# Sum of squares for the gated norm moved wholly onto GpSimd, and the wait that starts the post-norm gain multiply on VectorE

A Trainium2 kernel in raw Bass, reviewed for correctness before it was run.

## The reference

~~~python
import jax, jax.numpy as jnp
from jax import lax
import numpy as np
D_MODEL = 1024
BATCH = 1
SEQ = 512
DEPTH = 2
CHUNK = 64
N_MIXERS = 2
EPS = 1e-6
SSD_EXPAND = 2
SSD_D_INNER = SSD_EXPAND * D_MODEL
SSD_HEAD_DIM = 64
SSD_N_HEADS = SSD_D_INNER // SSD_HEAD_DIM
SSD_N_GROUPS = 8
SSD_HEADS_PER_GROUP = SSD_N_HEADS // SSD_N_GROUPS
SSD_D_STATE = 128
SSD_CONV_W = 4
SSD_BC_DIM = SSD_N_GROUPS * SSD_D_STATE
SSD_CONV_DIM = SSD_D_INNER + 2 * SSD_BC_DIM
SSD_IN_DIM = SSD_D_INNER + SSD_CONV_DIM + SSD_N_HEADS
SC_WIDTH = D_MODEL
SC_CONV_W = 3
FFN_HIDDEN = 2816
FFN_CONV_W = 3
N_SSD_LAYERS = (DEPTH + 1) // 2
N_SC_LAYERS = DEPTH // 2
kernel_name = "hybrid_ssd_shortconv_convffn_sandwich"
def rms_norm(x, g):
    xf = x.astype(jnp.float32)
    y = xf * lax.rsqrt(jnp.mean(xf * xf, axis=-1, keepdims=True) + EPS)
    return (y * g.astype(jnp.float32)).astype(x.dtype)
def causal_dwconv(x, w, b=None):
    k = w.shape[0]
    length = x.shape[1]
    xp = jnp.pad(x, ((0, 0), (k - 1, 0), (0, 0)))
    out = xp[:, 0:length] * w[0]
    for t in range(1, k):
        out = out + xp[:, t:t + length] * w[t]
    if b is not None:
        out = out + b
    return out
def ssd_scan(x, dt, a_head, b_in, c_in):
    bsz, length, h, p = x.shape
    g, n = b_in.shape[2], b_in.shape[3]
    r = h // g
    nc = length // CHUNK
    xf = (x.astype(jnp.float32) * dt[..., None]).reshape(bsz, nc, CHUNK, g, r, p)
    a = (dt * a_head).reshape(bsz, nc, CHUNK, g, r)
    a = jnp.moveaxis(a, 2, -1)
    a_cs = jnp.cumsum(a, axis=-1)
    bc = b_in.astype(jnp.float32).reshape(bsz, nc, CHUNK, g, n)
    cc = c_in.astype(jnp.float32).reshape(bsz, nc, CHUNK, g, n)
    seg = a_cs[..., :, None] - a_cs[..., None, :]
    tri = jnp.tril(jnp.ones((CHUNK, CHUNK), dtype=bool))
    lmat = jnp.exp(jnp.where(tri, seg, -jnp.inf))
    cb = jnp.einsum("bclgn,bcsgn->bcgls", cc, bc)
    y_diag = jnp.einsum("bcgls,bcgrls,bcsgrp->bclgrp", cb, lmat, xf)
    decay_states = jnp.exp(a_cs[..., -1:] - a_cs)
    states = jnp.einsum("bclgn,bcgrl,bclgrp->bcgrpn", bc, decay_states, xf)
    chunk_decay = jnp.exp(a_cs[..., -1])
    def step(s, inp):
        st, dec = inp
        return s * dec[..., None, None] + st, s
    init = jnp.zeros((bsz, g, r, p, n), jnp.float32)
    _, prev = lax.scan(step, init, (jnp.moveaxis(states, 1, 0), jnp.moveaxis(chunk_decay, 1, 0)))
    prev = jnp.moveaxis(prev, 0, 1)
    y_off = jnp.einsum("bclgn,bcgrpn,bcgrl->bclgrp", cc, prev, jnp.exp(a_cs))
    return (y_diag + y_off).reshape(bsz, length, h, p)
def ssd_mixer(h, w_in, conv_w, conv_b, dt_bias, a_log, d_skip, norm_w, w_out):
    bsz, length, _ = h.shape
    zxbcdt = h @ w_in
    z = zxbcdt[..., :SSD_D_INNER]
    xbc = zxbcdt[..., SSD_D_INNER:SSD_D_INNER + SSD_CONV_DIM]
    dt_raw = zxbcdt[..., SSD_D_INNER + SSD_CONV_DIM:]
    xbc = jax.nn.silu(causal_dwconv(xbc, conv_w, conv_b))
    xs = xbc[..., :SSD_D_INNER].reshape(bsz, length, SSD_N_HEADS, SSD_HEAD_DIM)
    bs = xbc[..., SSD_D_INNER:SSD_D_INNER + SSD_BC_DIM].reshape(bsz, length, SSD_N_GROUPS, SSD_D_STATE)
    cs = xbc[..., SSD_D_INNER + SSD_BC_DIM:].reshape(bsz, length, SSD_N_GROUPS, SSD_D_STATE)
    dt = jax.nn.softplus(dt_raw.astype(jnp.float32) + dt_bias.astype(jnp.float32))
    a_head = -jnp.exp(a_log.astype(jnp.float32))
    y = ssd_scan(xs, dt, a_head, bs, cs)
    y = y + xs.astype(jnp.float32) * d_skip.astype(jnp.float32)[:, None]
    y = y.reshape(bsz, length, SSD_D_INNER).astype(h.dtype)
    y = rms_norm(y * jax.nn.silu(z), norm_w)
    return y @ w_out
def shortconv_mixer(h, w_in, conv_w, w_out):
    bcv = h @ w_in
    gb = bcv[..., :SC_WIDTH]
    gc = bcv[..., SC_WIDTH:2 * SC_WIDTH]
    v = bcv[..., 2 * SC_WIDTH:]
    u = causal_dwconv(gc * v, conv_w)
    return (gb * u) @ w_out
def conv_ffn(h, w_up, conv_w, conv_b, w_down):
    up = h @ w_up
    gate = causal_dwconv(up[..., :FFN_HIDDEN], conv_w, conv_b)
    val = up[..., FFN_HIDDEN:]
    return (jax.nn.silu(gate) * val) @ w_down
def setup_inputs(seed: int = 0) -> dict:
    key = jax.random.key(seed)
    ks = jax.random.split(key, 20)
    f32 = jnp.float32
    nrm = lambda k, shape, s: jax.random.normal(k, shape, f32) * s
    x = jax.random.normal(ks[0], (BATCH, SEQ, D_MODEL), f32)
    gains = lambda k: 1.0 + nrm(k, (DEPTH, D_MODEL), 0.02)
    dt0 = jnp.exp(jax.random.uniform(ks[8], (N_SSD_LAYERS, SSD_N_HEADS), f32,
                                     np.float32(np.log(1e-3)), np.float32(np.log(1e-1))))
    return {
        "x": x,
        "mix_pre_g": gains(ks[1]),
        "mix_post_g": gains(ks[2]),
        "ffn_pre_g": gains(ks[3]),
        "ffn_post_g": gains(ks[4]),
        "ssd_w_in": nrm(ks[5], (N_SSD_LAYERS, D_MODEL, SSD_IN_DIM), D_MODEL ** -0.5),
        "ssd_conv_w": nrm(ks[6], (N_SSD_LAYERS, SSD_CONV_W, SSD_CONV_DIM), SSD_CONV_W ** -0.5),
        "ssd_conv_b": nrm(ks[7], (N_SSD_LAYERS, SSD_CONV_DIM), 0.01),
        "ssd_dt_bias": dt0 + jnp.log(-jnp.expm1(-dt0)),
        "ssd_A_log": jnp.log(jax.random.uniform(ks[9], (N_SSD_LAYERS, SSD_N_HEADS), f32, 1.0, 16.0)),
        "ssd_D": 1.0 + nrm(ks[10], (N_SSD_LAYERS, SSD_N_HEADS), 0.1),
        "ssd_norm_w": 1.0 + nrm(ks[11], (N_SSD_LAYERS, SSD_D_INNER), 0.02),
        "ssd_w_out": nrm(ks[12], (N_SSD_LAYERS, SSD_D_INNER, D_MODEL), SSD_D_INNER ** -0.5),
        "sc_w_in": nrm(ks[13], (N_SC_LAYERS, D_MODEL, 3 * SC_WIDTH), D_MODEL ** -0.5),
        "sc_conv_w": nrm(ks[14], (N_SC_LAYERS, SC_CONV_W, SC_WIDTH), SC_CONV_W ** -0.5),
        "sc_w_out": nrm(ks[15], (N_SC_LAYERS, SC_WIDTH, D_MODEL), SC_WIDTH ** -0.5),
        "ffn_w_up": nrm(ks[16], (DEPTH, D_MODEL, 2 * FFN_HIDDEN), D_MODEL ** -0.5),
        "ffn_conv_w": nrm(ks[17], (DEPTH, FFN_CONV_W, FFN_HIDDEN), FFN_CONV_W ** -0.5),
        "ffn_conv_b": nrm(ks[18], (DEPTH, FFN_HIDDEN), 0.01),
        "ffn_w_down": nrm(ks[19], (DEPTH, FFN_HIDDEN, D_MODEL), FFN_HIDDEN ** -0.5),
    }
def reference(x, mix_pre_g, mix_post_g, ffn_pre_g, ffn_post_g,
              ssd_w_in, ssd_conv_w, ssd_conv_b, ssd_dt_bias, ssd_A_log, ssd_D,
              ssd_norm_w, ssd_w_out, sc_w_in, sc_conv_w, sc_w_out,
              ffn_w_up, ffn_conv_w, ffn_conv_b, ffn_w_down):
    for i in range(DEPTH):
        j = i // N_MIXERS
        h = rms_norm(x, mix_pre_g[i])
        if i % N_MIXERS == 0:
            m = ssd_mixer(h, ssd_w_in[j], ssd_conv_w[j], ssd_conv_b[j], ssd_dt_bias[j],
                          ssd_A_log[j], ssd_D[j], ssd_norm_w[j], ssd_w_out[j])
        else:
            m = shortconv_mixer(h, sc_w_in[j], sc_conv_w[j], sc_w_out[j])
        x = x + rms_norm(m, mix_post_g[i])
        f = conv_ffn(rms_norm(x, ffn_pre_g[i]), ffn_w_up[i], ffn_conv_w[i], ffn_conv_b[i], ffn_w_down[i])
        x = x + rms_norm(f, ffn_post_g[i])
    return x
_drawn_inputs = setup_inputs
def setup_inputs(seed=0):
    import zlib
    import numpy as np
    out = dict(_drawn_inputs(seed))
    spreads = {}
    factors = {'ffn_post_g': 3.155, 'ssd_conv_b': 3.454, 'ffn_conv_b': 6.286}
    for name, (base, spread) in spreads.items():
        noise = np.random.default_rng([zlib.crc32(name.encode()), seed]).standard_normal(out[name].shape)
        drawn = base * np.exp(spread * noise) if base else spread * noise
        out[name] = __import__('jax').numpy.asarray(drawn.astype(out[name].dtype))
    for name, factor in factors.items():
        out[name] = (out[name] * factor).astype(out[name].dtype)
    return out
~~~

## The kernel before

This version passed the check below.

Parts that the change does not touch are left out, as marked.

~~~python
from contextlib import ExitStack
import concourse.bass as bass
from concourse import mybir
F32 = mybir.dt.float32
F32R = mybir.dt.float32r
ALU = mybir.AluOpType
ACT = mybir.ActivationFunctionType
P = 128
EPS = 1e-6
KT = 8
def build(nc, x, mix_pre_g, mix_post_g, ffn_pre_g, ffn_post_g, ssd_w_in, ssd_conv_w, ssd_conv_b,
          ssd_dt_bias, ssd_A_log, ssd_D, ssd_norm_w, ssd_w_out, sc_w_in, sc_conv_w, sc_w_out,
          ffn_w_up, ffn_conv_w, ffn_conv_b, ffn_w_down, out):
    _, T, D = x.shape
    C = T // P
    DT = D // P
    DEPTH = mix_pre_g.shape[0]
    INNER = ssd_norm_w.shape[1]
    IT = INNER // P
    HEADS = ssd_D.shape[1]
    GROUPS = 8
    HG = HEADS // GROUPS
    XG = IT // GROUPS
    HX = HG // XG
    HD = P // HX
    STATE = P
    SSD_CW = ssd_conv_w.shape[1]
    CONV_T = ssd_conv_w.shape[2] // P
    W = sc_conv_w.shape[2]
    WT = W // P
    HIDDEN = ffn_conv_b.shape[1]
    FT = HIDDEN // P
    CW = ffn_conv_w.shape[1]
    LATER = T - P
    EXPS = 3 + XG * HX
    HALF_D = D // 2
# ... lines 37 to 41 left out
    GAINS = CONV_T
    def col_gain(which, layer, k):
        return 1, GAINS + which * DEPTH * DT + layer * DT + k
    NORM_W = GAINS + 2 * DEPTH * DT
    MIX_PRE, FFN_PRE = range(2)
# ... lines 47 to 54 left out
    PAGES = {
# ... lines 56 to 63 left out
    ROWS = {n: max(at + s.shape[0] for at, s in page) for n, page in PAGES.items()}
    N_PAGE1 = len(PAGES[1])
    N_PARAM = sum(len(page) for page in PAGES.values())
# ... lines 67 to 69 left out
    AT_X, AT_B = INNER, 2 * INNER
    AT_C = AT_B + GROUPS * STATE
    AT_DT = AT_C + GROUPS * STATE
# ... lines 73 to 76 left out
    SOURCES = []
# ... lines 78 to 81 left out
    U_OUT = len(SOURCES)
    SOURCES += [flat(ssd_w_out[0], k) for k in range(IT)]
    U_UP, U_DOWN = [0, 0], [0, 0]
    for layer in range(DEPTH):
        if layer == 1:
            U_SC = len(SOURCES)
            SOURCES += [tall(w_sc, part * W + i * P) for i in range(WT) for part in (1, 2, 0)]
            U_SCO = len(SOURCES)
# ... lines 90 to 94 left out
    U_END = len(SOURCES)
    GU = 6
    SLOTS = 5
# ... lines 98 to 108 left out
    LAST = 4
# ... lines 110 to 115 left out
    UP_BANKS = [(6, 7, 0, 1), (0, 1, 2, 3)]
    SC_BANKS = (2, 3, 4, 5, 6, 7)
    AHEAD = 3
    LAG = 2
    acs_dram = nc.dram_tensor("acs_dram", [HEADS, T], F32, kind="Internal").ap()
    ctx = ExitStack()
    with ctx:
        def sb(name, shape, dt=F32, stack=ctx):
            return stack.enter_context(nc.sbuf_tensor(name, shape, dt))
        def sem(name):
            return ctx.enter_context(nc.semaphore(name))
        bank = [ctx.enter_context(nc.psum_tensor(f"bank{n}", [P, 512], F32)) for n in range(8)]
# ... lines 128 to 144 left out
        with ExitStack() as ssd:
# ... lines 146 to 155 left out
            z_act = sb("z_act", [P, XG, T], stack=ssd)
            square, total = sb("square", [P, 2, T], stack=ssd), sb("total", [P, T], stack=ssd)
            few = sb("few", [P, P], stack=ssd)
            decay, c_decay = (few[:, n * HG * C:n * HG * C + HG * (C - 1)].rearrange("p (h c) -> p h c", h=HG) for n in range(2))
            d_col = few[:, 2 * HG * C:2 * HG * C + IT]
            acs_tok, dt_tok = sb("acs_tok", [P, C, HEADS], stack=ssd), sb("dt_tok", [P, C, HEADS], stack=ssd)
            with ExitStack() as late:
                y_hi, y_lo = sb("y_hi", [P, IT, T], F32R, late), sb("y_lo", [P, IT, T], F32R, late)
            with ExitStack() as start:
                xn_tok = sb("xn_tok", [P, C, D], stack=start)
# ... lines 166 to 189 left out
        acs_stored, acs_landed, g_landed, out_stored = (sem(n) for n in ("acs_stored", "acs_landed", "g_landed", "out_stored"))
        w_hi_done, w_lo_done, unit_done = sem("w_hi_done"), sem("w_lo_done"), sem("unit_done")
        consts_done, x_squared, r_tok_root, r_tok_done = (sem(n) for n in ("consts_done", "x_squared", "r_tok_root", "r_tok_done"))
        xn_ready, xn_turned, page1_turned, pages_turned, par1_done, par_done = (
# ... lines 194 to 203 left out
        y_mm, y_step, y_hi_done, y_lo_done = (sem(n) for n in ("y_mm", "y_step", "y_hi_done", "y_lo_done"))
        squared, summed, y_sum_mm, q_done = (sem(n) for n in ("squared", "summed", "y_sum_mm", "q_done"))
        proj_done, sq_done, rest_done, root_done, scaled_done, r_post_done, x_done = (
            sem(n) for n in ("proj_done", "sq_done", "rest_done", "root_done", "scaled_done", "r_post_done", "x_done"))
        x_sq_done, x_turned, hi_done, lo_done = (sem(n) for n in ("x_sq_done", "x_turned", "hi_done", "lo_done"))
        pre_root, pre_done, row_mm, row_done, row2_done = (sem(n) for n in ("pre_root", "pre_done", "row_mm", "row_done", "row2_done"))
# ... lines 210 to 214 left out
        GROUP_BANKS = (6, 7, 0, 1, 0, 1)
        block = ctx.enter_context(nc.Block())
        @block.sync
        def _(sp):
            def load(u):
# ... lines 220 to 222 left out
                dst = w_raw[:, u % 2, :]
                sp.dma_start(dst.rearrange(view, n=P) if view else dst, src).then_inc(raw_landed[u % 2], 16)
            def load_gain(b):
                if b.nth == 0:
                    sp.wait_ge(y_lo_done, IT)
                else:
                    sp.wait_ge(scaled_done, 8 * b.nth)
                sp.dma_start(g_row[:], b.gain.partition_broadcast(P)).then_inc(g_landed, 16)
# ... lines 231 to 240 left out
                for at, src in PAGES[n]:
                    sp.dma_start(pages[at:at + src.shape[0], n, :], src).then_inc(params_landed, 16)
            sp.dma_start(d_b[:], ssd_D[0].partition_broadcast(P)).then_inc(small_landed, 16)
            for g in range(GROUPS):
                for u in range(GU * g, GU * g + GU):
                    if u >= 2:
                        load(u)
                    if u == GU * g + (2 if g else 4):
                        if g == 0:
                            sp.wait_ge(acs_stored, 16)
                        else:
                            sp.wait_ge(exps_done, EXPS * g)
                        sp.dma_start(acs_b[:], acs_dram[g * HG:(g + 1) * HG, :].partition_broadcast(P)).then_inc(acs_landed, 16)
            for b in back:
                first = {0: U_OUT, 1: U_UP[0], 2: U_SC, 3: U_UP[1]}[b.nth]
                for u in range(first, b.end):
                    load(u)
                    if u == b.end - LAST - 2:
                        load_gain(b)
            for c in range(C):
                for half in range(2):
                    sp.wait_ge(x_done, 8 * 3 + 2 * c + half + 1)
                    cols = slice(half * HALF_D, (half + 1) * HALF_D)
                    sp.dma_start(out[0, c * P:(c + 1) * P, cols], x_tok[:, c, cols]).then_inc(out_stored, 16)
            sp.wait_ge(out_stored, 16 * 2 * C)
        @block.gpsimd
        def _(pool):
            pool.memset(eps[:], EPS).then_inc(consts_done, 1)
            pool.memset(ident[:], 1.0).then_inc(consts_done, 1)
            pool.memset(tri[:], 1.0).then_inc(consts_done, 1)
            pool.wait_ge(consts_done, 3)
            pool.affine_select(out=ident[:], in_=ident[:], compare_op=ALU.is_equal, fill=0.0, base=0,
                               pattern=[[-1, P]], channel_multiplier=1).then_inc(consts_done, 1)
            pool.affine_select(out=tri[:], in_=tri[:], compare_op=ALU.is_ge, fill=0.0, base=0,
                               pattern=[[1, P]], channel_multiplier=-1).then_inc(consts_done, 1)
            pool.memset(ones[:], 1.0).then_inc(consts_done, 1)
            pool.wait_ge(consts_done, 5)
            pool.tensor_tensor(pair[:], ident[:, 0:HEADS], ident[:, HEADS:2 * HEADS], ALU.add).then_inc(pair_done, 1)
            pool.memset(total[:], 0.0).then_inc(summed, 1)
            for n in range(IT - 1):
                pool.wait_ge(squared, n + 1)
                pool.wait_ge(summed, n + 1)
                pool.tensor_tensor(total[:], total[:], square[:, n % 2, :], ALU.add).then_inc(summed, 1)
        @block.scalar
        def _(act):
            split_at = [0]
            def splits_to(end):
                for u in range(split_at[0], min(end, U_END)):
                    act.wait_ge(raw_landed[u % 2], 16 * (u // 2 + 1))
                    if before(u) is not None:
                        act.wait_ge(unit_done, before(u) + 1)
                    elif u == U_OUT + 3:
                        act.wait_ge(seg_done, GROUPS)
                    elif u == U_OUT + 4:
                        act.wait_ge(scan_done, GROUPS)
                    nc.scalar.activation(w_hi[slot(u)][:], w_raw[:, u % 2, :], ACT.Copy).then_inc(w_hi_done, 1)
                    split_at[0] = u + 1
            act.wait_ge(consts_done, 1)
            nc.scalar.activation(unread[:, 0:1], eps[:], ACT.Sqrt)
            for c in range(C):
                act.wait_ge(x_landed[c], 16)
                nc.scalar.activation(xn_tok[:, c, :], x_tok[:, c, :], ACT.Square, accum_out=sum_sq[:, c:c + 1]).then_inc(x_squared, 1)
                act.wait_ge(x_squared, c + 1)
                nc.scalar.activation(r_tok[:, c:c + 1], sum_sq[:, c:c + 1], ACT.Sqrt, bias=eps[:], scale=1.0 / D).then_inc(r_tok_root, 1)
            act.wait_ge(page1_turned, 1)
            nc.scalar.copy(par[:, 1, 0:ROWS[1]], bank[6][:, 0:ROWS[1]]).then_inc(par1_done, 1)
            act.wait_ge(wdt_landed, 16)
            nc.scalar.activation(wdt[:, :, 0:HEADS], wdt_raw[:], ACT.Copy).then_inc(wdt_split, 1)
            act.wait_ge(par1_done, 1)
            for k in range(DT):
                act.wait_ge(xn_turned, k + 1)
                nc.scalar.activation(h_hi[:, k, :], bank[k % 6][:], ACT.Copy, scale=one(col_gain(MIX_PRE, 0, k))).then_inc(h0_hi_done, 1)
                if k == 1:
                    splits_to(1)
            splits_to(3)
            act.wait_ge(small_landed, 48)
            nc.scalar.activation(a_log_b[:], a_log_b[:], ACT.Exp).then_inc(dt_act, 1)
            act.wait_ge(pages_turned, 1)
            for n in (0, 2, 3):
# ... lines 320 to 324 left out
            act.wait_ge(par_done, 1)
            def conv_in(g, f, page_tile, split=True):
                act.wait_ge(unit_done, GU * g + f + 1)
                if f >= 2:
                    act.wait_ge(conv_step, 12 * g + (f - 1) * (SSD_CW - 1))
# ... lines 330 to 335 left out
            def conv_out(g, f):
                act.wait_ge(conv_step, 12 * g + (f + 1) * (SSD_CW - 1))
                nc.scalar.activation(feat[:, f, :], feat[:, f, :], ACT.Silu).then_inc(silu_done, 1)
            conv_in(0, 0, CONV_T - 2 * GROUPS, split=False)
            act.wait_ge(dt_vec, 1)
            nc.scalar.activation(dt_e[:], dt_u[:], ACT.Abs).then_inc(dt_act, 1)
# ... lines 342 to 364 left out
            for g in range(GROUPS):
# ... lines 366 to 371 left out
                if g == 0:
                    exps(g)
                else:
                    conv_out(g, 2)
                conv_out(g, 3)
                act.wait_ge(unit_done, GU * g + 5)
                nc.scalar.activation(z_act[:, 0, :], bank[0][:], ACT.Silu).then_inc(evicted, 1)
                splits_to(GU * g + 4 + 4)
                act.wait_ge(cb_turned, 2 * g + 2)
                nc.scalar.copy(b_tok[:], bank[3][:, 0:LATER]).then_inc(b_tok_done, 1)
                if g == 0:
                    exps_row(g)
                act.wait_ge(unit_done, GU * g + 6)
                nc.scalar.activation(z_act[:, 1, :], bank[1][:], ACT.Silu).then_inc(evicted, 1)
                act.wait_ge(states_mm, 2 * g + 1)
# ... lines 387 to 391 left out
                for j in range(XG):
# ... lines 393 to 395 left out
                    if n >= 2:
                        act.wait_ge(summed, n)
                    nc.scalar.activation(square[:, n % 2, :], feat[:, 2 + j, :], ACT.Square).then_inc(squared, 1)
                if g < GROUPS - 1:
                    conv_in(g + 1, 1, CONV_T - GROUPS + g + 1)
                    exps_row(g + 1)
            x_sums_so_far = [0]
            def post_sum(b, c, half):
                if 2 * c + half < 7:
                    act.wait_ge(proj_done, 7 * b.nth + 2 * c + half + 1)
                else:
                    act.wait_ge(unit_done, b.end)
                at = 2 * c + half
                if x_sums_so_far[0]:
                    act.wait_ge(x_sq_done, x_sums_so_far[0])
                nc.scalar.activation(r_row[:, half, :], bank[b.banks[c][half]][:], ACT.Square,
                                     accum_out=sums[:, b.nth, at:at + 1]).then_inc(sq_done, 1)
                act.wait_ge(sq_done, 8 * b.nth + at + 1)
                if half == 0:
                    if b.nth == 0 and c == 0:
                        act.wait_ge(q_done, 1)
                    nc.scalar.activation(rest_sum[:, b.nth, c:c + 1], sums[:, b.nth, at:at + 1], ACT.Identity,
                                         bias=q_tok[:, c:c + 1] if b.nth == 0 else eps[:], scale=1.0 / D).then_inc(rest_done, 1)
                else:
                    act.wait_ge(rest_done, C * b.nth + c + 1)
# ... lines 421 to 502 left out
        def _(dve):
            split_at = [0]
            def splits_to(end):
                for u in range(split_at[0], min(end, U_END)):
                    dve.wait_ge(w_hi_done, u + 1)
# ... lines 508 to 526 left out
            splits_to(3)
            def conv(g, f, page_tile, split=True):
                dve.wait_ge(evicted, GU * g + f + 1)
                for tap in range(SSD_CW - 1):
# ... lines 531 to 542 left out
            for h in range(HX):
                nc.vector.tensor_copy(d_col[h * HD:(h + 1) * HD, :], d_b[h * HD:(h + 1) * HD, :].rearrange("p (t h) -> p h t", h=HX)[:, h, :])
            conv(0, 0, CONV_T - 2 * GROUPS, split=False)
            dve.wait_ge(dt_act, 4)
            nc.vector.scalar_tensor_tensor(out=dt_tok[:].rearrange("p c h -> p (c h)"), in0=dt_u[:], scalar=0.0, in1=dt_e[:],
# ... lines 548 to 600 left out
                dve.wait_ge(states_mm, 2 * g + 2)
                dve.wait_ge(prev0_done, g + 1)
                for c in range(1, C - 1):
                    if c > 1:
                        dve.wait_ge(state_step, 4 * g + 2 * (c - 1))
                    nc.vector.tensor_tensor(by_head(prev[:, c, :]), by_head(prev[:, c - 1, :]),
                                            c_decay[:, :, c:c + 1].to_broadcast([P, HG, HD]), ALU.mult).then_inc(state_step, 1)
                    dve.wait_ge(state_step, 4 * g + 2 * (c - 1) + 1)
                    nc.vector.tensor_tensor(prev[:, c, :], prev[:, c, :],
                                            bank[6 + c // 2][:, c % 2 * HG * HD:(c % 2 + 1) * HG * HD], ALU.add).then_inc(state_step, 1)
                splits_to(GU * g + 5 + 4)
                if g < GROUPS - 1:
                    segments(g + 1)
                dve.wait_ge(evicted, GU * (g + 1))
                dve.wait_ge(exps_done, EXPS * (g + 1))
                for j in range(XG):
                    at = 8 * g + 4 * j
                    dve.wait_ge(y_mm, XG * g + j + 1)
                    nc.vector.tensor_tensor(e_row[:, j, :], e_row[:, j, :], bank[2 + j][:, P:], ALU.mult).then_inc(y_step, 1)
                    nc.vector.scalar_tensor_tensor(out=feat[:, 2 + j, :], in0=feat[:, 2 + j, :],
                                                   scalar=d_col[:, g * XG + j:g * XG + j + 1], in1=bank[4 + j][:],
                                                   op0=ALU.mult, op1=ALU.add).then_inc(y_step, 1)
                    dve.wait_ge(y_step, at + 2)
                    nc.vector.tensor_tensor(feat[:, 2 + j, P:], feat[:, 2 + j, P:], e_row[:, j, :], ALU.add).then_inc(y_step, 1)
                    dve.wait_ge(y_step, at + 3)
                    nc.vector.tensor_tensor(feat[:, 2 + j, :], feat[:, 2 + j, :], z_act[:, j, :], ALU.mult).then_inc(y_step, 1)
                for j in range(XG):
                    n = XG * g + j
                    dve.wait_ge(y_hi_done, n + 1)
                    nc.vector.scalar_tensor_tensor(out=y_lo[:, n, :], in0=feat[:, 2 + j, :],
                                                   scalar=one(col_norm_w(n)), in1=y_hi[:, n, :].bitcast(F32),
                                                   op0=ALU.mult, op1=ALU.subtract).then_inc(y_lo_done, 1)
                if g < GROUPS - 1:
                    splits_to(GU * (g + 1) + 4)
            def scale(b, c, half):
                at = 8 * b.nth + 2 * c + half
                cols = slice(half * HALF_D, (half + 1) * HALF_D)
                if c == 0 and half == 0:
                    dve.wait_ge(g_landed, 16 * (b.nth + 1))
                dve.wait_ge(sq_done, at + 1)
                nc.vector.tensor_tensor(scaled[:, c % 2, cols], bank[b.banks[c][half]][:], g_row[:, cols], ALU.mult).then_inc(scaled_done, 1)
            def residual(b, c):
                dve.wait_ge(root_done, C * b.nth + c + 1)
                nc.vector.reciprocal(r_post[:, b.nth, c:c + 1], root[:, b.nth, c:c + 1]).then_inc(r_post_done, 1)
                dve.wait_ge(scaled_done, 8 * b.nth + 2 * c + 2)
                dve.wait_ge(r_post_done, C * b.nth + c + 1)
                for half in range(2):
                    cols = slice(half * HALF_D, (half + 1) * HALF_D)
                    nc.vector.scalar_tensor_tensor(out=x_tok[:, c, cols], in0=scaled[:, c % 2, cols], scalar=r_post[:, b.nth, c:c + 1],
                                                   in1=x_tok[:, c, cols], op0=ALU.mult, op1=ALU.add).then_inc(x_done, 1)
            def low(b, c):
                for q in range(2):
                    dve.wait_ge(hi_done, 8 * b.nth + 2 * c + q + 1)
                    for i in range(4):
                        k, cols = 4 * q + i, slice(c * P, (c + 1) * P)
                        last = nc.vector.scalar_tensor_tensor(out=h_lo[:, k, cols], in0=bank[b.banks[c][q]][:, i * P:(i + 1) * P],
                                                              scalar=one(col_gain(*b.pre, k)), in1=h_hi[:, k, cols].bitcast(F32),
                                                              op0=ALU.mult, op1=ALU.subtract)
                    last.then_inc(lo_done, 1)
            def boundary(b):
                splits_to(b.end + 1)
                scale(b, 0, 0)
                scale(b, 0, 1)
                residual(b, 0)
                scale(b, 1, 0)
                scale(b, 1, 1)
                residual(b, 1)
                if b.pre:
                    low(b, 0)
                scale(b, 2, 0)
                scale(b, 2, 1)
                residual(b, 2)
                if b.pre:
                    low(b, 1)
                scale(b, 3, 0)
                splits_to(b.end + 1 + 1)
                scale(b, 3, 1)
                residual(b, 3)
                if not b.pre:
                    return
                splits_to(b.end + AHEAD)
                low(b, 2)
                low(b, 3)
                dve.wait_ge(pre_root, b.nth + 1)
                nc.vector.reciprocal(r_pre_tok[:, b.nth, :], r_pre_tok[:, b.nth, :]).then_inc(pre_done, 1)
                splits_to(b.end + AHEAD + 2)
                dve.wait_ge(row_done, b.nth + 1)
            def taps(n, cols):
# ... lines 689 to 698 left out
            def ffn_up(layer, t):
                u, n = U_UP[layer] + 2 * t, HID0[2 * layer] + t
                banks = [UP_BANKS[layer][2 * (t % 2) + half] for half in range(2)]
                dve.wait_ge(unit_done, u + 1)
                nc.vector.tensor_tensor(cpad[:, CW - 1:CW - 1 + T], bank[banks[0]][:], r_row[:, 0, :], ALU.mult).then_inc(gate_in, 1)
                splits_to(u + 4)
                taps(n, lambda tap: col_ffn_w(layer, tap, t))
                dve.wait_ge(unit_done, u + 2)
                nc.vector.tensor_tensor(side[:], bank[banks[1]][:], r_row[:, 0, :], ALU.mult).then_inc(side_in, 1)
                sides[0] += 1
                splits_to(u + 5)
                dve.wait_ge(side_in, sides[0])
                dve.wait_ge(act_done, HID0[layer] + t + 1 if layer == 0 else FT + t + 1)
                nc.vector.tensor_tensor(gated[:], side[:], acc[:], ALU.mult).then_inc(gated_done, 1)
                low_hidden(n, t)
            def sc_in(i):
                u, n = U_SC + 3 * i, HID0[1] + i
                banks = [SC_BANKS[3 * (i % 2) + part] for part in range(3)]
                dve.wait_ge(unit_done, u + 1)
                nc.vector.tensor_tensor(side[:], bank[banks[0]][:], r_row[:, 1, :], ALU.mult).then_inc(side_in, 1)
                sides[0] += 1
                splits_to(u + 4)
                dve.wait_ge(side_in, sides[0])
                dve.wait_ge(unit_done, u + 2)
                nc.vector.tensor_tensor(cpad[:, CW - 1:CW - 1 + T], side[:], bank[banks[1]][:], ALU.mult).then_inc(gate_in, 1)
                splits_to(u + 5)
                taps(n, lambda tap: col_sc_w(tap, i))
                dve.wait_ge(unit_done, u + 3)
                nc.vector.tensor_tensor(side[:], bank[banks[2]][:], r_row[:, 0, :], ALU.mult).then_inc(side_in, 1)
                sides[0] += 1
# ... lines 729 to 750 left out
            boundary(back[3])
        @block.tensor
        def _(pe):
            def three(dst, wh, wl, xh, xl, start, stop):
                nc.tensor.matmul(dst, wh, xh, start=start, stop=False)
                nc.tensor.matmul(dst, wl, xh, start=False, stop=False)
                return nc.tensor.matmul(dst, wh, xl, start=False, stop=stop)
            def keep_warm(n, spare):
                for _ in range(n):
                    nc.tensor.matmul(bank[spare][:, 0:P], tri[:], ident[:], start=True, stop=True)
            def unit(u, dst, behind={}):
                pe.wait_ge(w_lo_done, u + 1)
                hi, lo = w_hi[slot(u)], w_lo[slot(u)]
                for k in range(KT):
                    cols = slice(k * P, (k + 1) * P)
                    last = three(dst, hi[:, cols], lo[:, cols], h_hi[:, k, :], h_lo[:, k, :], k == 0, k == KT - 1)
                    if k in behind:
                        behind[k]()
                last.then_inc(unit_done, 1)
            def half_unit(u, b, dst, part):
                if part == 0:
# ... lines 772 to 779 left out
                if part:
                    last.then_inc(unit_done, 1)
            def turn(b, c):
                for q in range(2):
# ... lines 784 to 788 left out
            def project(b, in_hi, in_lo, landed, free, between={}):
                k0 = 0
                for n, size in enumerate(b.groups):
                    final = n == len(b.groups) - 1
                    for c in range(C):
                        if n == 0 and c in free:
                            free[c]()
                        for half in range(2):
# ... lines 797 to 800 left out
                            for k in range(k0, k0 + size):
# ... lines 802 to 810 left out
                                if c == C - 1 and half == 1:
                                    last.then_inc(unit_done, 1)
                                    if final and b.pre and k == k0 + 1:
                                        turn(b, 2)
                                elif final and k == b.tiles - 1:
                                    last.then_inc(proj_done, 1)
                        if final and b.pre and c in (1, 2):
                            turn(b, c - 1)
                    k0 += size
            def enter(b, banks):
                for n in range(AHEAD):
                    if n == AHEAD - 1:
                        turn(b, 3)
                    half_unit(b.end + n, b, bank[banks[n]], 0)
                for n in range(AHEAD):
                    half_unit(b.end + n, b, bank[banks[n]], 1)
                pe.wait_ge(pre_done, b.nth + 1)
                for c in range(C):
                    last = nc.tensor.transpose(bank[b.banks[3][0]][:, c * P:(c + 1) * P],
                                               r_pre_tok[:, b.nth, c:c + 1].to_broadcast([P, P]), ident[:])
                last.then_inc(row_mm, 1)
            def turn_xn(k, c):
                return nc.tensor.transpose(bank[k % 6][:, c * P:(c + 1) * P], xn_tok[:, c, k * P:(k + 1) * P], ident[:])
            pe.wait_ge(consts_done, 5)
            keep_warm(10, 7)
            for c in range(C):
# ... lines 837 to 841 left out
                if c == 1:
                    pe.wait_ge(page1_landed, 16 * N_PAGE1)
                    nc.tensor.transpose(bank[6][:, 0:ROWS[1]], pages[0:ROWS[1], 1, :], ident[0:ROWS[1], 0:ROWS[1]]).then_inc(page1_turned, 1)
                if c == 0:
                    keep_warm(4, 7)
            def turn_dt():
                pe.wait_ge(pair_done, 1)
                for c in range(C):
                    last = nc.tensor.matmul(bank[4][:, c * HEADS:(c + 1) * HEADS], dt_row[:, c * P:(c + 1) * P], pair[0:2 * HEADS, :],
                                            start=True, stop=True)
                last.then_inc(dt_mm, 1)
            def turn_pages():
                pe.wait_ge(params_landed, 16 * (N_PARAM - N_PAGE1))
                for n in (0, 2, 3):
                    last = nc.tensor.transpose(bank[5][:, n * P:n * P + ROWS[n]], pages[0:ROWS[n], n, :], ident[0:ROWS[n], 0:ROWS[n]])
                last.then_inc(pages_turned, 1)
            def turn_acs():
                pe.wait_ge(dt_vec, 3)
                for c in range(C):
                    last = nc.tensor.matmul(bank[2][0:HEADS, c * P:(c + 1) * P], a_tok[:, c * HEADS:(c + 1) * HEADS], tri[:],
                                            start=True, stop=True)
                last.then_inc(acs_mm, 1)
                nc.tensor.matmul(bank[3][:, 0:C * HEADS], tri[:], a_tok[:], start=True, stop=True).then_inc(acs_mm, 1)
            pe.wait_ge(wdt_split, 2)
            hi, lo = w_hi[slot(0)], w_lo[slot(0)]
            for at in range(DT + LAG):
                if at < DT:
                    pe.wait_ge(h0_hi_done, at + 1)
                    nc.tensor.matmul(bank[7][0:2 * HEADS, :], wdt[:, at, :], h_hi[:, at, :], start=at == 0, stop=False)
                    pe.wait_ge(h0_lo_done, at + 1)
                    last = nc.tensor.matmul(bank[7][0:2 * HEADS, :], wdt[:, at, :], h_lo[:, at, :], start=False, stop=at == DT - 1)
                    if at == DT - 1:
                        last.then_inc(dt_row_mm, 1)
# ... lines 875 to 880 left out
                if at >= LAG:
# ... lines 882 to 887 left out
                    if k == DT - 1:
                        last.then_inc(unit_done, 1)
            pe.wait_ge(dt_row_done, 1)
            turn_dt()
            unit(1, bank[GROUP_BANKS[1]][:], behind={5: turn_acs})
            for g in range(GROUPS):
# ... lines 894 to 904 left out
                for c in range(C):
                    span = slice(c * P, (c + 1) * P)
                    last = nc.tensor.matmul(bank[2][:, span], feat[:, 0, span], feat[:, 1, span], start=True, stop=True)
                last.then_inc(cb_turned, 1)
                for c in range(C - 1):
                    last = nc.tensor.transpose(bank[3][:, c * P:(c + 1) * P], feat[:, 0, c * P:(c + 1) * P], ident[:])
                last.then_inc(cb_turned, 1)
                for j in range(XG):
                    pe.wait_ge(silu_done, 4 * g + 3 + j)
                    for c in range(C):
                        last = nc.tensor.transpose(bank[4 + j][:, c * P:(c + 1) * P], feat[:, 2 + j, c * P:(c + 1) * P], ident[:])
                    last.then_inc(x_tok_turned, 1)
                unit(u + 5, bank[GROUP_BANKS[5]][:])
                pe.wait_ge(b_tok_done, g + 1)
                pe.wait_ge(xdt_done, 3 * g + 3)
                for c in range(C - 1):
                    last = nc.tensor.matmul(bank[6 + c // 2][:, c % 2 * HG * HD:(c % 2 + 1) * HG * HD], b_tok[:, c * P:(c + 1) * P],
                                            xdd[:, c, :], start=True, stop=True)
                    if c:
                        last.then_inc(states_mm, 1)
                pe.wait_ge(mask_step, 2 * g + 2)
                for j in range(XG):
                    for c in range(C):
                        for h in range(HX):
                            cols = slice(j * P + h * HD, j * P + (h + 1) * HD)
                            last = nc.tensor.matmul(bank[4 + j][h * HD:(h + 1) * HD, c * P:(c + 1) * P], xdt[:, c, cols],
                                                    mask[:, j * HX + h, c * P:(c + 1) * P], start=True, stop=True)
                last.then_inc(scan_done, 1)
                pe.wait_ge(prev0_done, g + 1)
                pe.wait_ge(state_step, 4 * (g + 1))
                for j in range(XG):
                    for c in range(1, C):
                        last = nc.tensor.matmul(bank[2 + j][:, c * P:(c + 1) * P], prev[:, c - 1, j * P:(j + 1) * P],
                                                feat[:, 1, c * P:(c + 1) * P], start=True, stop=True)
                    last.then_inc(y_mm, 1)
                if g < GROUPS - 1:
                    unit(u + GU, bank[GROUP_BANKS[0]][:])
                    unit(u + GU + 1, bank[GROUP_BANKS[1]][:])
            def y_landed(k):
                pe.wait_ge(y_lo_done, k + 1)
            def z_taken():
                pe.wait_ge(evicted, GU * GROUPS)
            def y_taken():
                pe.wait_ge(y_step, 8 * (GROUPS - 1) + 6)
            def sum_y():
                pe.wait_ge(summed, IT)
                for c in range(C):
                    nc.tensor.matmul(bank[5][:, c:c + 1], total[:, c * P:(c + 1) * P], ones[:], start=c == 0, stop=False)
                pe.wait_ge(squared, IT)
                for c in range(C):
                    last = nc.tensor.matmul(bank[5][:, c:c + 1], square[:, (IT - 1) % 2, c * P:(c + 1) * P], ones[:],
                                            start=False, stop=c == C - 1)
                last.then_inc(y_sum_mm, 1)
            def q_taken():
                pe.wait_ge(q_done, 1)
            def y_out():
                y_taken()
                sum_y()
            project(back[0], y_hi, y_lo, y_landed, {1: z_taken, 2: y_taken}, {(3, 0): y_out, (3, 1): q_taken})
            def up(layer):
                b = back[2 * layer]
                banks = UP_BANKS[layer]
                enter(b, banks)
                for n in range(AHEAD, 2 * FT):
                    t = n // 2
                    if t >= 2:
                        if n % 2 == 0:
                            pe.wait_ge(gate_in, HID0[2 * layer] + t - 1)
                        else:
                            pe.wait_ge(side_in, (0, FT + 2 * WT)[layer] + t - 1)
                    unit(U_UP[layer] + n, bank[banks[n % 4]][:])
            def hid_landed(first):
                def wait(k):
                    pe.wait_ge(hid_lo_done, first + k + 1)
                return wait
            def taken(gates, sides):
                def wait():
                    pe.wait_ge(gate_in, gates)
                    pe.wait_ge(side_in, sides)
                return wait
            up(0)
            project(back[1], hid_hi, hid_lo, hid_landed(HID0[0]), {2: taken(FT - 1, FT - 1), 3: taken(FT, FT)})
            enter(back[1], SC_BANKS)
            for n in range(AHEAD, 3 * WT):
                i, part = n // 3, n % 3
                if i >= 2:
                    if part == 1:
                        pe.wait_ge(gate_in, HID0[1] + i - 1)
                    else:
                        pe.wait_ge(side_in, FT + 2 * (i - 2) + (1 if part == 0 else 2))
                unit(U_SC + n, bank[SC_BANKS[n % 6]][:])
            g1, s1 = HID0[1], FT
# ... lines 997 to 1002 left out
_INS = ["x", "mix_pre_g", "mix_post_g", "ffn_pre_g", "ffn_post_g", "ssd_w_in", "ssd_conv_w", "ssd_conv_b", "ssd_dt_bias",
        "ssd_A_log", "ssd_D", "ssd_norm_w", "ssd_w_out", "sc_w_in", "sc_conv_w", "sc_w_out", "ffn_w_up", "ffn_conv_w",
        "ffn_conv_b", "ffn_w_down"]
def kernel(**inputs):
    import numpy as np
    import concourse.bacc as bacc
    from concourse.bass_utils import run_bass_kernel_spmd
    nc = bacc.Bacc("TRN2", target_bir_lowering=False, num_devices=1)
    arrays, args = {}, []
    for name in _INS:
        a = np.ascontiguousarray(inputs[name])
        arrays[f"in_{name}"] = a
        args.append(nc.dram_tensor(f"in_{name}", a.shape, mybir.dt.from_np(a.dtype), kind="ExternalInput").ap())
    args.append(nc.dram_tensor("out_0", inputs["x"].shape, F32, kind="ExternalOutput").ap())
# ... lines 1017 to 1020 left out
~~~

## The change

The change shortens the path around the output projections. GpSimd now adds all sixteen squared tiles into `total`, so the tensor engine needs four matmuls against `ones` instead of eight to get the per-token sums. In `scale`, VectorE starts its gain multiply as soon as the projection has landed in PSUM, in step with ScalarE's squaring of the same result rather than after it.

~~~diff
--- before.py
+++ after.py
@@ -276,9 +276,9 @@
             pool.memset(ones[:], 1.0).then_inc(consts_done, 1)
             pool.wait_ge(consts_done, 5)
             pool.tensor_tensor(pair[:], ident[:, 0:HEADS], ident[:, HEADS:2 * HEADS], ALU.add).then_inc(pair_done, 1)
             pool.memset(total[:], 0.0).then_inc(summed, 1)
-            for n in range(IT - 1):
+            for n in range(IT):
                 pool.wait_ge(squared, n + 1)
                 pool.wait_ge(summed, n + 1)
                 pool.tensor_tensor(total[:], total[:], square[:, n % 2, :], ALU.add).then_inc(summed, 1)
         @block.scalar
@@ -636,9 +636,12 @@
                 at = 8 * b.nth + 2 * c + half
                 cols = slice(half * HALF_D, (half + 1) * HALF_D)
                 if c == 0 and half == 0:
                     dve.wait_ge(g_landed, 16 * (b.nth + 1))
-                dve.wait_ge(sq_done, at + 1)
+                if 2 * c + half < 7:
+                    dve.wait_ge(proj_done, 7 * b.nth + 2 * c + half + 1)
+                else:
+                    dve.wait_ge(unit_done, b.end)
                 nc.vector.tensor_tensor(scaled[:, c % 2, cols], bank[b.banks[c][half]][:], g_row[:, cols], ALU.mult).then_inc(scaled_done, 1)
             def residual(b, c):
                 dve.wait_ge(root_done, C * b.nth + c + 1)
                 nc.vector.reciprocal(r_post[:, b.nth, c:c + 1], root[:, b.nth, c:c + 1]).then_inc(r_post_done, 1)
@@ -946,15 +949,11 @@
                 pe.wait_ge(evicted, GU * GROUPS)
             def y_taken():
                 pe.wait_ge(y_step, 8 * (GROUPS - 1) + 6)
             def sum_y():
-                pe.wait_ge(summed, IT)
+                pe.wait_ge(summed, IT + 1)
                 for c in range(C):
-                    nc.tensor.matmul(bank[5][:, c:c + 1], total[:, c * P:(c + 1) * P], ones[:], start=c == 0, stop=False)
-                pe.wait_ge(squared, IT)
-                for c in range(C):
-                    last = nc.tensor.matmul(bank[5][:, c:c + 1], square[:, (IT - 1) % 2, c * P:(c + 1) * P], ones[:],
-                                            start=False, stop=c == C - 1)
+                    last = nc.tensor.matmul(bank[5][:, c:c + 1], total[:, c * P:(c + 1) * P], ones[:], start=True, stop=True)
                 last.then_inc(y_sum_mm, 1)
             def q_taken():
                 pe.wait_ge(q_done, 1)
             def y_out():
~~~

## The check

The check is the build for the chip, then a run in the instruction-level simulator with its race detector on. The run must end, and the outputs must be finite and agree with the reference within bounds. The ways it can end:

A. it passes
B. a data race: two accesses to the same memory (SBUF, PSUM or DRAM) that nothing orders, a PSUM bank conflict among them
C. a semaphore race: a wait that different increments can meet, or an increment or clear that is not ordered with a wait and can change what the wait sees
D. deadlock or hang: instructions wait on each other for ever, whether the build finds the cycle, the simulator stops, or the run times out
E. NaN or inf turns up in an output or on the way
F. wrong values: finite, but they differ from the reference by more than the check allows
G. a read of memory that was never written or still holds another tile's data, or an access out of bounds
H. the build refuses the kernel: no space, an operand or instruction that the hardware rules do not allow, or a check of the builder such as low-precision accumulation
I. the chip stops the program with an error

## The review, before the run

**GpSimd sum.** `for n in range(IT)` now makes 16 adds. With the memset, `summed` reaches 17, which is what `pe.wait_ge(summed, IT + 1)` asks. ScalarE raises `squared` `GROUPS * XG` = 16 times, so the last `pool.wait_ge(squared, n + 1)` is met. No new cycle arises, because the last add depends only on ScalarE's last square.

**Reuse of `square`.** ScalarE waits for `summed >= n` before writing slot `n % 2`. That value means the memset and adds 0 to n-2 are done, so the slot's previous reader has finished. Nothing reads slot 1 after the last add. `total` is read by the tensor engine only after the seventeenth increment. Later users of this space that were ordered behind `y_sum_mm` stay ordered behind it.

**`bank[5]` flags.** Each of the four matmuls writes its own column once with `start=True, stop=True`. A later start clears written-bits and not data, and nothing accumulates afterwards. `turn_dt` already uses the same form. The sum has the same terms as before, in fp32, so the numerics are safe.

**Counts in `scale`.** `proj_done` rises seven times per boundary, and the eighth result is signalled by `unit_done` reaching `b.end`. The new waits, `7 * b.nth + 2 * c + half + 1` and `b.end`, copy those in `post_sum`. Both semaphores only rise, and each wait is met earlier than the old one. There is no deadlock and no read of an unfinished accumulation.

**`scaled` and `x_tok`.** `scaled[:, c % 2]` is rewritten two rows later. In between, `residual(b, 1)` waits on a `r_post_done` that VectorE raises after `residual(b, 0)`. `residual` still waits on `root_done`, which needs both squares, so `x_done` implies that both engines have read the banks of that row.

**First write of `scaled`.** It may lie over SSD buffers, and the layout is left out. It is now ordered by `g_landed` (hence `y_lo_done` at IT) and `proj_done`. The old wait also implied ScalarE's sixteenth square, which reads `feat[:, 3, :]`. The new wait implies that square too: the tensor engine raises `proj_done` only after `pe.wait_ge(summed, IT + 1)`, and GpSimd's last add waits for `squared` at 16.

**PSUM banks in `scale`: the least trusted place.** For every `(c, half)`, ScalarE runs `activation(r_row[:, half, :], bank[b.banks[c][half]][:], ACT.Square, ...)` after `proj_done >= 7 * b.nth + 2 * c + half + 1`, or for the eighth half after `unit_done >= b.end`. VectorE now runs `tensor_tensor(scaled[...], bank[b.banks[c][half]][:], g_row[:, cols], ALU.mult)` after exactly the same value.

Take `b.nth = 0, c = 0, half = 0`. Both engines are released by `proj_done = 1`. Each streams 512 columns over all 128 partitions of one bank. VectorE's other wait, `g_landed >= 16`, does not involve ScalarE's square. Nothing orders the two reads in either direction, and their durations are long enough to overlap. The pattern repeats for up to 8 halves at 4 boundaries.

The removed line `dve.wait_ge(sq_done, at + 1)` was what separated them. `scale` uses no output of the square, so bank separation is a plausible reason for that line. The Trainium skill's page on PSUM says that two different engines in one bank and quadrant at once collide, two reads included, and that the colliding readers mostly get wrong data.

The rest of the kernel respects banks. For example, `if c: last.then_inc(states_mm, 1)` holds ScalarE off bank 6 until both of its halves are written. The remaining doubt is whether the detector counts a pair of reads. The values alone would agree with the reference.

Chances: A 0.25, B 0.66, C 0.02, D 0.02, E 0.01, F 0.02, G 0.01, H 0.005, I 0.005.

Forecast: B

## The result

The version failed with a data race.

~~~text
PsumBankConflict: PSUM bank conflict (core 0): Activation READ(bank6) and the earlier DVE READ(bank6) both use PSUM bank 6, partitions 0-31, and nothing orders them: the earlier instruction is DVE instruction #474 and engine Activation is only synchronized with DVE instructions through #472. Two engines may not access one 2048-byte PSUM bank within the same 32-partition quadrant at the same time, reads included and whether or not their bytes overlap (here partitions 0-127 on DVE and 0-127 on Activation): the bank is one single-ported RAM per partition and the hardware does not arbitrate. On trn2 the NEFF runs to completion and NRT reports TRAINIUM_NC_ERROR_TYPE_PSUM_COLLISION (NRT_EXEC_COMPLETED_WITH_ERR, code 1004), a colliding read can return corrupted data and a colliding Activation or DVE write is mostly dropped; measured for every pairing of a PE write, an Activation read or write and a DVE read or write in one block, clean across quadrants and across banks. Order the two with a semaphore wait, or put them on different banks. (neuron-cc's scheduler fences such pairs, in a pass concourse does not run; Tile serializes the accesses to each PSUM bank.)
Prior Instruction I-3235 : DVE TensorTensor wait:S[proj_done]>=1 out=[dt.float32@scaled_set:[[2048, 128], [1, 512]]] in=[dt.float32@bank6_set:[[512, 128], [1, 512]], dt.float32@g_row_set:[[1024, 128], [1, 512]]] op=AluOpType.mult  update:S[scaled_done]++1
Current Instruction I-1254 : ACT Activation wait:S[proj_done]>=1 out=[dt.float32@r_row_set:[[1024, 128], [1, 512]], dt.float32@small_set+9:[[128, 128], [1, 1]]] in=[dt.float32@bank6_set:[[512, 128], [1, 512]], 0, 1, 0] func=ActivationFunctionType.Square  update:S[sq_done]++1
~~~

## The repair

A later version passed the same check. Against the failing version:

~~~diff
--- before.py
+++ after.py
@@ -199,18 +199,19 @@
         evicted, seg_done, exps_done, conv_step, silu_done = (
             sem(n) for n in ("evicted", "seg_done", "exps_done", "conv_step", "silu_done"))
         cb_turned, b_tok_done, mask_step, scan_done = (sem(n) for n in ("cb_turned", "b_tok_done", "mask_step", "scan_done"))
         x_tok_turned, xdt_done, states_mm, prev0_done, state_step = (
             sem(n) for n in ("x_tok_turned", "xdt_done", "states_mm", "prev0_done", "state_step"))
         y_mm, y_step, y_hi_done, y_lo_done = (sem(n) for n in ("y_mm", "y_step", "y_hi_done", "y_lo_done"))
         squared, summed, y_sum_mm, q_done = (sem(n) for n in ("squared", "summed", "y_sum_mm", "q_done"))
         proj_done, sq_done, rest_done, root_done, scaled_done, r_post_done, x_done = (
             sem(n) for n in ("proj_done", "sq_done", "rest_done", "root_done", "scaled_done", "r_post_done", "x_done"))
+        quarter_scaled, x_quarter_done = sem("quarter_scaled"), sem("x_quarter_done")
         x_sq_done, x_turned, hi_done, lo_done = (sem(n) for n in ("x_sq_done", "x_turned", "hi_done", "lo_done"))
         pre_root, pre_done, row_mm, row_done, row2_done = (sem(n) for n in ("pre_root", "pre_done", "row_mm", "row_done", "row2_done"))
         gate_in, side_in, acc_done, tap_done, act_done, gated_done, hid_hi_done, hid_lo_done = (
             sem(n) for n in ("gate_in", "side_in", "acc_done", "tap_done", "act_done", "gated_done", "hid_hi_done", "hid_lo_done"))
         def one(page_col):
             return par[:, page_col[0], page_col[1]:page_col[1] + 1]
         HID0 = [0, FT, FT + WT]
         GROUP_BANKS = (6, 7, 0, 1, 0, 1)
         block = ctx.enter_context(nc.Block())
@@ -251,42 +252,54 @@
                         else:
                             sp.wait_ge(exps_done, EXPS * g)
                         sp.dma_start(acs_b[:], acs_dram[g * HG:(g + 1) * HG, :].partition_broadcast(P)).then_inc(acs_landed, 16)
             for b in back:
                 first = {0: U_OUT, 1: U_UP[0], 2: U_SC, 3: U_UP[1]}[b.nth]
                 for u in range(first, b.end):
                     load(u)
                     if u == b.end - LAST - 2:
                         load_gain(b)
-            for c in range(C):
+            for c in range(C - 1):
                 for half in range(2):
                     sp.wait_ge(x_done, 8 * 3 + 2 * c + half + 1)
                     cols = slice(half * HALF_D, (half + 1) * HALF_D)
                     sp.dma_start(out[0, c * P:(c + 1) * P, cols], x_tok[:, c, cols]).then_inc(out_stored, 16)
-            sp.wait_ge(out_stored, 16 * 2 * C)
+            sp.wait_ge(x_done, 8 * 3 + 2 * C - 1)
+            sp.dma_start(out[0, LATER:T, HALF_D:D], x_tok[:, C - 1, HALF_D:D]).then_inc(out_stored, 16)
+            sp.wait_ge(x_quarter_done, 1)
+            sp.dma_start(out[0, LATER:T, 0:D // 4], x_tok[:, C - 1, 0:D // 4]).then_inc(out_stored, 16)
+            sp.wait_ge(x_done, 8 * 3 + 2 * C)
+            sp.dma_start(out[0, LATER:T, D // 4:HALF_D], x_tok[:, C - 1, D // 4:HALF_D]).then_inc(out_stored, 16)
+            sp.wait_ge(out_stored, 16 * (2 * C + 1))
         @block.gpsimd
         def _(pool):
             pool.memset(eps[:], EPS).then_inc(consts_done, 1)
             pool.memset(ident[:], 1.0).then_inc(consts_done, 1)
             pool.memset(tri[:], 1.0).then_inc(consts_done, 1)
             pool.wait_ge(consts_done, 3)
             pool.affine_select(out=ident[:], in_=ident[:], compare_op=ALU.is_equal, fill=0.0, base=0,
                                pattern=[[-1, P]], channel_multiplier=1).then_inc(consts_done, 1)
             pool.affine_select(out=tri[:], in_=tri[:], compare_op=ALU.is_ge, fill=0.0, base=0,
                                pattern=[[1, P]], channel_multiplier=-1).then_inc(consts_done, 1)
             pool.memset(ones[:], 1.0).then_inc(consts_done, 1)
             pool.wait_ge(consts_done, 5)
             pool.tensor_tensor(pair[:], ident[:, 0:HEADS], ident[:, HEADS:2 * HEADS], ALU.add).then_inc(pair_done, 1)
             pool.memset(total[:], 0.0).then_inc(summed, 1)
             for n in range(IT):
                 pool.wait_ge(squared, n + 1)
                 pool.wait_ge(summed, n + 1)
                 pool.tensor_tensor(total[:], total[:], square[:, n % 2, :], ALU.add).then_inc(summed, 1)
+            pool.wait_ge(scaled_done, 8 * 3 + 2 * C - 1)
+            pool.wait_ge(r_post_done, C * 3 + C)
+            quarter = scaled[:, (C - 1) % 2, 0:D // 4]
+            pool.tensor_scalar(quarter, quarter, r_post[:, 3, C - 1:C], None, ALU.mult).then_inc(quarter_scaled, 1)
+            pool.wait_ge(quarter_scaled, 1)
+            pool.tensor_tensor(x_tok[:, C - 1, 0:D // 4], x_tok[:, C - 1, 0:D // 4], quarter, ALU.add).then_inc(x_quarter_done, 1)
         @block.scalar
         def _(act):
             split_at = [0]
             def splits_to(end):
                 for u in range(split_at[0], min(end, U_END)):
                     act.wait_ge(raw_landed[u % 2], 16 * (u // 2 + 1))
                     if before(u) is not None:
                         act.wait_ge(unit_done, before(u) + 1)
                     elif u == U_OUT + 3:
@@ -631,32 +644,29 @@
                                                    scalar=one(col_norm_w(n)), in1=y_hi[:, n, :].bitcast(F32),
                                                    op0=ALU.mult, op1=ALU.subtract).then_inc(y_lo_done, 1)
                 if g < GROUPS - 1:
                     splits_to(GU * (g + 1) + 4)
             def scale(b, c, half):
                 at = 8 * b.nth + 2 * c + half
                 cols = slice(half * HALF_D, (half + 1) * HALF_D)
                 if c == 0 and half == 0:
                     dve.wait_ge(g_landed, 16 * (b.nth + 1))
-                if 2 * c + half < 7:
-                    dve.wait_ge(proj_done, 7 * b.nth + 2 * c + half + 1)
-                else:
-                    dve.wait_ge(unit_done, b.end)
+                dve.wait_ge(sq_done, at + 1)
                 nc.vector.tensor_tensor(scaled[:, c % 2, cols], bank[b.banks[c][half]][:], g_row[:, cols], ALU.mult).then_inc(scaled_done, 1)
             def residual(b, c):
                 dve.wait_ge(root_done, C * b.nth + c + 1)
                 nc.vector.reciprocal(r_post[:, b.nth, c:c + 1], root[:, b.nth, c:c + 1]).then_inc(r_post_done, 1)
                 dve.wait_ge(scaled_done, 8 * b.nth + 2 * c + 2)
                 dve.wait_ge(r_post_done, C * b.nth + c + 1)
-                for half in range(2):
-                    cols = slice(half * HALF_D, (half + 1) * HALF_D)
-                    nc.vector.scalar_tensor_tensor(out=x_tok[:, c, cols], in0=scaled[:, c % 2, cols], scalar=r_post[:, b.nth, c:c + 1],
-                                                   in1=x_tok[:, c, cols], op0=ALU.mult, op1=ALU.add).then_inc(x_done, 1)
+                parts = [(HALF_D, D), (D // 4, HALF_D)] if b.pre is None and c == C - 1 else [(0, HALF_D), (HALF_D, D)]
+                for at, end in parts:
+                    nc.vector.scalar_tensor_tensor(out=x_tok[:, c, at:end], in0=scaled[:, c % 2, at:end], scalar=r_post[:, b.nth, c:c + 1],
+                                                   in1=x_tok[:, c, at:end], op0=ALU.mult, op1=ALU.add).then_inc(x_done, 1)
             def low(b, c):
                 for q in range(2):
                     dve.wait_ge(hi_done, 8 * b.nth + 2 * c + q + 1)
                     for i in range(4):
                         k, cols = 4 * q + i, slice(c * P, (c + 1) * P)
                         last = nc.vector.scalar_tensor_tensor(out=h_lo[:, k, cols], in0=bank[b.banks[c][q]][:, i * P:(i + 1) * P],
                                                               scalar=one(col_gain(*b.pre, k)), in1=h_hi[:, k, cols].bitcast(F32),
                                                               op0=ALU.mult, op1=ALU.subtract)
                     last.then_inc(lo_done, 1)
~~~

## Which parts matter

Each of these was run through the same check:

- only the part of the repair at lines 208 to 208 (from `x_sq_done, x_turned, hi_done, lo_done = (sem(n) for n in ("x_sq_done",`) of the failing version: failed with a data race, as before
- only the part of the repair at lines 260 to 260 (from `for c in range(C):`) of the failing version: failed with a data race, as before
- only the part of the repair at lines 640 to 643 (from `if 2 * c + half < 7:`) of the failing version: passed the check
- only the part of the repair at lines 650 to 653 (from `for half in range(2):`) of the failing version: failed with a data race, as before

## Why

**The fault.** The change replaced `dve.wait_ge(sq_done, at + 1)` in `scale` with `dve.wait_ge(proj_done, 7 * b.nth + 2 * c + half + 1)`, and with `dve.wait_ge(unit_done, b.end)` for the eighth half. ScalarE's `post_sum` waits for the same values before its `ACT.Square` of `bank[b.banks[c][half]][:]`. VectorE's `tensor_tensor` in `scale` reads that same bank. After the change both engines are released by one increment from the tensor engine, and neither waits for the other.

**The reported pair.** Both instructions in the message carry `S[proj_done]>=1`. The threshold is `7 * b.nth + 2 * c + half + 1`, which equals 1 only for `b.nth = 0, c = 0, half = 0`.

The DVE instruction is the multiply that writes `scaled` and raises `scaled_done`. The ACT instruction is the square that writes `r_row` and the accumulated sum and raises `sq_done`. Each reads 512 columns of bank 6 on partitions 0-127.

The checker recorded the DVE read first, as DVE instruction #474. ScalarE was synchronized with DVE only through #472, so no wait on ScalarE covers #474. In the other direction, the removed wait on `sq_done` was what held VectorE until the square had finished. VectorE's other wait, on `g_landed`, depends on the gain load, and that load waits for `y_lo_done`; neither is raised by ScalarE's square.

Both accesses are reads, so no data dependency exists between them. The conflict is over the bank itself: the message counts reads and does not ask whether the bytes overlap.

**What the repair does.** The block at lines 640 to 643 puts `dve.wait_ge(sq_done, at + 1)` back. For the first half this means VectorE waits for `sq_done >= 1`, which ScalarE raises when its square of that bank completes. The two reads are then ordered, ScalarE first. The same holds for every later half, because `at` counts 8 halves per boundary and `sq_done` rises once per half. This part alone passed the check. It cures the conflict rather than silencing it, since the reads can no longer overlap. The price is the concurrency that the change had introduced.

**What has nothing to do with it.** The other tested parts each failed as before: the new semaphores at line 208, the shortened bound of the store loop at line 260, and the split in `residual` at lines 650 to 653. Together with the stores added after that loop and the new GpSimd tail they rearrange the last row's residual and its store. Those stores and the GpSimd tail were not run on their own, but the passing single part leaves them out, so they are not needed.

The other half of the failing change is cleared as well. The loop `for n in range(IT)`, the wait `summed >= IT + 1` and the four matmuls with `start=True, stop=True` all remained in the version that passed with only lines 640 to 643 restored.

**What is not settled.** The message names one pair. Whether the detector would have reported the later halves and the other boundaries is not shown, though the code gives them the same shape. Whether `scaled` overlaps any buffer that ScalarE's sixteenth square reads is also not shown, because the layout is left out.

## On a chip

It would probably do harm on a chip. The Trainium skill's PSUM page reports that a ScalarE read and a VectorE read of one bank and quadrant, when they overlap, raise the collision error and mostly return wrong data, and the tool message names the same error and says that a colliding read can return corrupted data. Both reads are released by the same semaphore value and each spans a whole bank, but this kernel itself was not run on a chip.

## The review in hindsight

The review was right in letter, place and mechanism. The deciding step was to set the new wait of `scale` beside the wait already in `post_sum` and see that "Both engines are released by `proj_done = 1`" for one bank, then to look for any other edge and find that `g_landed` does not involve ScalarE's square. The message reported exactly that trip.

It also did not stop at the fact that `scale` uses no output of the square. It asked what else the removed line might have ordered, and bank separation was the answer.

Its stated doubt, "whether the detector counts a pair of reads", is answered by the message's "reads included". Its clearance of the GpSimd sum is confirmed by the run with only lines 640 to 643 repaired. `scaled` over `feat` is no second unordered pair: `proj_done` follows the wait `summed >= IT + 1`, which follows ScalarE's sixteenth square.

## What to carry to other kernels

Before replacing a wait because no data flows across it, list every PSUM bank that the two engines both touch, reads included. Two consumers on ScalarE and VectorE released by the same producer value are unordered unless some other wait orders them, and on one bank and quadrant that is a conflict even if both only read. Either chain the second consumer to the first one's completion, or place their operands in different banks or quadrants.
